# A change to a kernel

A Trainium2 kernel in Tile for eight cores. Each change is traced through the code before it is run; then its result is given, and at the end why.

## The inputs

From the reference program:

~~~python
D_MODEL = 1024
BATCH = 1
SEQ = 512
DEPTH = 1
ATTN_HEADS = 8
HEAD_DIM = 64
ATTN_WIDTH = ATTN_HEADS * HEAD_DIM
CONV_WIDTH = D_MODEL - ATTN_WIDTH
CONV_KERNEL = 31
D_FF = 2816
FFN_KERNEL = 3
BLOCK_Q = 128
IN_WIDTH = 3 * ATTN_WIDTH + 2 * CONV_WIDTH
EPS = 1e-6
MIX_WIDTH = D_MODEL
HG_HEADS = 4
HG_DK = 128
HG_DV = 128
HG_KEY_WIDTH = HG_HEADS * HG_DK
HG_VAL_WIDTH = HG_HEADS * HG_DV
HG_CHUNK = 64
ATT_HEADS = 8
ATT_KV_HEADS = 2
ATT_GROUP = ATT_HEADS // ATT_KV_HEADS
ATT_HD = 64
ATT_Q_WIDTH = ATT_HEADS * ATT_HD
ATT_KV_WIDTH = ATT_KV_HEADS * ATT_HD
WINDOW = 128
ATT_BLOCK = 128
HG_COLS = 2 * HG_KEY_WIDTH + 2 * HG_VAL_WIDTH
ATT_COLS = ATT_Q_WIDTH + 2 * ATT_KV_WIDTH
IN_COLS = HG_COLS + ATT_COLS
CONV_W = 3
_drawn_inputs = setup_float32
def setup_float32(seed=0):
    out = dict(first_inputs(seed))
    for name, value in second_inputs(seed + 1).items():
        if name != "x":
            out[name + "_2"] = value
    return out
def setup_float32(seed=0):
    import zlib
    import numpy as np
    out = dict(_drawn_inputs(seed))
    spreads = {}
    factors = {'norm1_g': 3.983,
     'q_norm_g': 8.0,
     'k_norm_g': 8.0,
     'conv_dw_b': 4.268,
     'conv_ln_g': 5.813,
     'conv_ln_b': 8.0,
     'norm2_g': 4.181,
     'ffn_dw_b': 8.0,
     'norm_mix_w_2': 3.323,
     'b_attn_2': 47.008,
     'hg_norm_w_2': 18.988,
     'sinks_2': 64.0,
     'norm_ffn_w_2': 12.406,
     'conv_b_2': 17.893,
     'final_norm_w_2': 22.957}
    for name, (base, spread) in spreads.items():
        noise = np.random.default_rng([zlib.crc32(name.encode()), seed]).standard_normal(out[name].shape)
        drawn = base * np.exp(spread * noise) if base else spread * noise
        out[name] = __import__('jax').numpy.asarray(drawn.astype(out[name].dtype))
    for name, factor in factors.items():
        out[name] = (out[name] * factor).astype(out[name].dtype)
    return out
def setup_inputs():
    return {k: jnp.asarray(v).astype(jnp.bfloat16) for k, v in setup_float32(0).items()}
~~~

## The kernel

This version passes the check below. Parts that the changes do not touch are left out, as marked.

~~~python
from contextlib import ExitStack
import concourse.bass as bass
from concourse import mybir
BF = mybir.dt.bfloat16
F32 = mybir.dt.float32
HF = mybir.dt.float16
ALU = mybir.AluOpType
ACTF = mybir.ActivationFunctionType
AX = mybir.AxisListType
ENG = mybir.EngineType
GROUPS = [list(range(8))]
EPS = 1e-6
NEG = -1.0e9
ALL8 = ("core_a", "core_b", "hbm")
TW = (128, 128, 96)
LO = slice(0, 64)
HI = slice(64, 128)
def input_shard_spec():
    return {
        "conv_dw_w": (None, None, ALL8),
        "conv_dw_b": (None, ALL8),
        "conv_ln_g": (None, ALL8),
        "conv_ln_b": (None, ALL8),
        "ffn_dw_w": (None, None, ALL8),
        "ffn_dw_b": (None, ALL8),
        "lb_logits_2": (None, ("core_a", "core_b")),
        "hg_norm_w_2": (None, "hbm"),
        "sinks_2": (None, ALL8),
        "w_gate_2": (None, None, ALL8),
        "w_up_2": (None, None, ALL8),
        "conv_w_2": (None, None, ALL8),
        "conv_b_2": (None, ALL8),
    }
def _dump(name, ap):
    pass
def kernel(tc, ins, outs):
    with tc.manual_schedule(engines={ENG.Activation, ENG.PE, ENG.DVE}):
        _body(tc, ins, outs)
def _body(tc, ins, outs):
# ... lines 40 to 42 left out
    vec = nc.vector
    pool = nc.gpsimd
    mm = nc.tensor.matmul
    def exchange(*pairs, **kw):
        with tc.collective(replica_groups=GROUPS, shared_outs=[d for d, _ in pairs], sems=len(pairs)) as cc:
            incs = [cc.remote_dma_broadcast_einops(d, s, remote_sem=m, **kw) for (d, s), m in zip(pairs, cc.sems)]
            for (d, _), m, inc in zip(pairs, cc.sems, incs):
                cc.wait_inc(m, inc, acquire=[d])
    def all_gather(*pairs):
        exchange(*pairs, repeat="R p f -> S p R f")
    def all_to_all(dst, src):
        exchange((dst, src), rearrange="R p S f -> S p R f")
    def after(dma, ins):
        tc.add_manual_dep(dma.ins, ins.ins.name,
                          mybir.DependencyInfo(mybir.DependencyClass.Sync, mybir.DependencyReason.DATA), reason="weights behind the exchange")
# ... lines 58 to 64 left out
    ):
        def bank(name):
            return pm.tile([128, 512], F32, name=name, tag="mm")
        def small(name):
            return pq.tile([128, 512], F32, name=name, tag="sm")
        def tbank(name, dt):
            return ptp.tile([128, 1024], dt, name=name, tag="tp")
        ph1 = ExitStack()
        w1 = ph1.enter_context(tc.sbuf_pool(name="w1", bufs=1))
        x_sb = w1.tile([128, 4, 1024], BF, name="x_sb")
        xv = ins["x"][0].rearrange("(t p) d -> p t d", p=128)
        for t in range(4):
            nc.sync.dma_start(out=x_sb[:, t, :], in_=xv[:, t, :])
        pid = nc.sync.partition_id()
        rg = pid // 2
# ... lines 80 to 82 left out
        vta = cst.tile([128, 128], BF, name="vta")
        vec.memset(vta[:], 0.0)
        vtb = cst.tile([32, 128], BF, name="vtb")
        vec.memset(vtb[:], 0.0)
        vtd = cst.tile([32, 128], BF, name="vtd")
# ... lines 88 to 92 left out
        vtg = cst.tile([8, 128], BF, name="vtg")
# ... lines 94 to 98 left out
        win = wts.tile([128, 8, 320], BF, name="win")
# ... lines 100 to 105 left out
        vtc = cst.tile([3, 128], BF, name="vtc")
# ... lines 107 to 109 left out
        wout = wts.tile([128, 8, 512], BF, name="wout", tag="wout")
        sp(out=wout[LO, :, :], in_=ins["w_out"][0][0:512, half].rearrange("(r p) c -> p r c", p=64))
        sp(out=wout[HI, :, :], in_=ins["w_out"][0][512:1024, half].rearrange("(r p) c -> p r c", p=64))
        wup = wts.tile([128, 8, 704], BF, name="wup", tag="wup")
        for i in range(2):
            sp(out=wup[:, :, i * 352:(i + 1) * 352],
               in_=ins["w_up"][0, :, bass.ds(pid * 352 + i * 2816, 352)].rearrange("(k p) c -> p k c", p=128))
        def load_down(t, src, j, gate):
            w = TW[j]
            d = sp(out=t[0:w, :, j, :], in_=src[:, half].rearrange("(r q) c -> q r c", q=352)[j * 128:j * 128 + w, :, :])
            if gate is not None:
                after(d, gate)
        xo = wk.tile([128, 512], BF, name="xo")
# ... lines 123 to 126 left out
        wdown = wts.tile([128, 8, 3, 512], BF, name="wdown", tag="wdown")
        def conv_vectors(t, base, wn, bn):
            for j, w in enumerate(TW):
                sp(out=t[base + 3 * j:base + 3 * j + 3, 0:w], in_=ins[wn][0, :, j * 128:j * 128 + w])
            sp(out=t[base + 9:base + 11, :], in_=ins[bn][0, 0:256].rearrange("(j p) -> j p", p=128))
            sp(out=t[base + 11:base + 12, 0:96], in_=ins[bn][:, 256:352])
# ... lines 133 to 138 left out
        bv = cst.tile([1, 64], BF, name="bv")
        sp(out=bv[:], in_=ins["b_attn_2"][:, bass.ds(kv * 64 + 640, 64)])
        sink_b = cst.tile([128, 1], BF, name="sink_b")
        sp(out=sink_b[:], in_=ins["sinks_2"][0:1, 0:1].broadcast_to([128, 1]))
        identf = cst.tile([128, 128], F32, name="identf")
# ... lines 144 to 146 left out
        mhalf = cst.tile([128, 4], F32, name="mhalf")
        pool.memset(mhalf[:], -0.5)
        wz = cst.tile([128, 512], BF, name="wz")
        vec.memset(wz[:], 0.0)
        onesf = cst.tile([128, 128], F32, name="onesf")
        vec.memset(onesf[:], 1.0)
        ones = cst.tile([128, 128], BF, name="ones")
        vec.memset(ones[:], 1.0)
        bd = cst.tile([128, 128], BF, name="bd")
# ... lines 156 to 158 left out
        hind = cst.tile([128, 2], F32, name="hind")
        vec.memset(hind[:], 0.0)
        vec.memset(hind[LO, 0:1], 1.0)
        vec.memset(hind[HI, 1:2], 1.0)
        eps_t = cst.tile([128, 1], F32, name="eps_t")
        vec.memset(eps_t[:], EPS)
        ident = cst.tile([128, 128], BF, name="ident")
        vec.tensor_copy(ident[:], identf[:])
        identh = cst.tile([128, 128], HF, name="identh")
        vec.tensor_copy(identh[:], identf[:])
        idst = cst.tile([128, 64], F32, name="idst")
        vec.tensor_copy(idst[LO, :], identf[LO, 0:64])
        vec.tensor_copy(idst[HI, :], identf[HI, 64:128])
        zer = cst.tile([128, 512], F32, name="zer")
        vec.memset(zer[:], 0.0)
        cpad = w1.tile([128, 544], HF, name="cpad")
        vec.memset(cpad[:], 0.0)
        msk1 = cst.tile([128, 128], BF, name="msk1")
        pool.memset(msk1[:], 0.0)
        pool.affine_select(out=msk1[:], in_=msk1[:], pattern=[[-1, 128]], compare_op=ALU.is_gt,
                           fill=NEG, base=0, channel_multiplier=1)
        msk2 = cst.tile([128, 256], BF, name="msk2")
        pool.memset(msk2[:], 0.0)
        pool.affine_select(out=msk2[:, 0:128], in_=msk2[:, 0:128], pattern=[[1, 128]], compare_op=ALU.is_gt,
                           fill=NEG, base=0, channel_multiplier=-1)
        pool.affine_select(out=msk2[:, 128:256], in_=msk2[:, 128:256], pattern=[[-1, 128]], compare_op=ALU.is_ge,
                           fill=NEG, base=0, channel_multiplier=1)
        tri = cst.tile([128, 128], F32, name="tri")
        pool.memset(tri[:], 1.0)
        pool.affine_select(out=tri[:], in_=tri[:], pattern=[[1, 128]], compare_op=ALU.is_ge,
                           fill=0.0, base=0, channel_multiplier=-1)
        pool.memset(tri[LO, 64:128], 0.0)
        def warm(n):
            ps = small("warm")
            for _ in range(n):
                mm(ps[:], lhsT=wz[:, 0:128], rhs=wz[:], start=True, stop=True)
        warm(8)
        va = cst.tile([128, 128], F32, name="va")
        vg = cst.tile([128, 8], F32, name="vg")
        ssq = w1.tile([128, 4], F32, name="ssq")
        junk = w1.tile([128, 1024], BF, name="junk", tag="sg3")
        junk2 = w1.tile([128, 1024], BF, name="junk2", tag="sg2")
        xg = w1.tile([128, 8, 512], HF, name="xg")
        xps = {}
        def x_transpose(h):
            for kq in range(2):
                xps[h, kq] = (bank("xps")[:].bitcast(BF) if h else tbank("xps", BF)[:]).rearrange("p (k r) -> p k r", k=4)
            for t in range(2):
                for k in range(8):
                    nc.tensor.transpose(xps[h, k // 4][:, k % 4, t * 128:(t + 1) * 128], x_sb[:, 2 * h + t, k * 128:(k + 1) * 128], ident[:])
        def x_gain(h):
            for k in range(8):
                o, i = xg[:, k, h * 256:(h + 1) * 256], xps[h, k // 4][:, k % 4, :]
                if k >= 4:
                    act(o, i, ACTF.Copy, scale=vg[:, k:k + 1])
                else:
                    vec.tensor_scalar(o, i, vg[:, k:k + 1], None, ALU.mult)
        act(junk2[:], x_sb[:, 0, :], ACTF.Square, accum_out=ssq[:, 0:1])
        x_transpose(0)
        tpg = bank("tpg")[:].bitcast(BF)
        nc.tensor.transpose(tpg[:, 0:8], vtg[:], ident[0:8, 0:8])
        vec.tensor_copy(vg[:], tpg[:, 0:8])
        x_gain(0)
        warm(1)
        x_transpose(1)
        tpa = small("tpa")[:].bitcast(BF)
        nc.tensor.transpose(tpa[:, 0:128], vta[:], ident[:])
        x_gain(1)
        act(junk2[:], x_sb[:, 2, :], ACTF.Square, accum_out=ssq[:, 2:3])
        act(junk2[:], x_sb[:, 1, :], ACTF.Square, accum_out=ssq[:, 1:2])
        vec.scalar_tensor_tensor(junk[:], x_sb[:, 3, :], 1.0, x_sb[:, 3, :], ALU.mult, ALU.mult, accum_out=ssq[:, 3:4])
        vec.tensor_copy(va[:], tpa[:, 0:128])
        def rsqrt(o, i, scale):
            act(o, i, ACTF.Ln, scale=scale, bias=eps_t[:])
            act(o, o, ACTF.Exp, scale=-0.5)
        def split(cols, name):
            hl = wk.tile([128, 2, cols.shape[1]], BF, name=name + "_hl", tag="hl", bufs=2)
            vec.tensor_copy(hl[:, 0, :], cols)
            vec.tensor_tensor(hl[:, 1, :], cols, hl[:, 0, :], ALU.subtract)
            return hl
        def lay(o, hl, t):
            for j in range(2):
                mm(o, lhsT=hl[:, j, t:t + 1].broadcast_to([128, o.shape[0]]), rhs=ident[:], start=(j == 0), stop=(j == 1))
        def spread(ps, hl):
            for t in range(4):
                lay(ps[:, t * 128:(t + 1) * 128], hl, t)
        warm(5)
        ab_ps = bank("ab_ps")
        rstd1 = w1.tile([128, 4], F32, name="rstd1")
        rsqrt(rstd1[:], ssq[:], 1.0 / 1024)
        nc.scalar.preload_act_table_set("sigmoid_and_others")
        rbd = split(rstd1[:], "rb1")
        rbp = small("rbp")
        rb1 = w1.tile([128, 512], F32, name="rb1")
        for k in range(8):
            if k == 7:
                spread(rbp, rbd)
            mm(ab_ps[:], lhsT=win[:, k, 0:128], rhs=xg[:, k, :], start=(k == 0), stop=(k == 7))
        vec.tensor_copy(rb1[:], rbp[:])
        cdg = w1.tile([128, 16, 64], BF, name="cdg")
        pool.tensor_tensor(cdg[:], idst[:].unsqueeze(1).broadcast_to([128, 16, 64]),
                           va[:, 10:26].unsqueeze(2).broadcast_to([128, 16, 64]), ALU.mult)
        def row_rstd(ss, name):
            r = wk.tile([128, 4], F32, name=name)
            pool.tensor_scalar(r[:], ss, 1.0 / 1024, EPS, ALU.mult, ALU.add)
            pool.tensor_tensor(r[:], r[:], mhalf[:], ALU.pow)
            return r
        qk_ps = bank("qk_ps")
        for k in range(8):
            mm(qk_ps[:], lhsT=win[:, k, 128:256], rhs=xg[:, k, :], start=(k == 0), stop=(k == 7))
        ab = w1.tile([128, 512], F32, name="ab")
        vec.tensor_tensor(ab[:], ab_ps[:], rb1[:], ALU.mult)
        def sigmoid_exp(o, i):
            act(o, i, ACTF.Exp, scale=-1.0)
            act(o, o, ACTF.Ln, bias=1.0)
            act(o, o, ACTF.Exp, scale=-1.0)
        sgb = w1.tile([64, 512], F32, name="sgb")
        act(sgb[:], ab[HI, :], ACTF.Sigmoid)
        nc.scalar.preload_act_table_set("natural_log_exp_and_others")
        vec.tensor_tensor(cpad[LO, 30:542], ab[LO, :], sgb[:], ALU.mult)
        vec.tensor_copy(cpad[HI, 29:541], cpad[LO, 30:542])
        qk = w1.tile([128, 512], F32, name="qk")
        vec.tensor_tensor(qk[:], qk_ps[:], rb1[:], ALU.mult)
        vc = cst.tile([128, 3], F32, name="vc")
        tpc = tbank("tpc", BF)
        nc.tensor.transpose(tpc[:, 0:3], vtc[:], ident[0:3, 0:3])
        vec.tensor_copy(vc[:], tpc[:, 0:3])
        qks = w1.tile([128, 512], BF, name="qks")
        act(qks[:], qk[:], ACTF.Square)
        cv_ps = bank("cv_ps")
        def conv_taps(taps):
            for i in taps:
                for h in range(2):
                    mm(cv_ps[h * 64:h * 64 + 64, 0:256], lhsT=cdg[:, i, :], rhs=cpad[:, 2 * i + h * 256:2 * i + h * 256 + 256],
                       start=(i == 0), stop=(i == 15))
        warm(4)
        conv_taps(range(10))
        qss = small("qss")
        mm(qss[:], lhsT=bd[:], rhs=qks[:], start=True, stop=True)
        conv_taps(range(10, 16))
        v_ps = bank("v_ps")
        def values(ts):
            for t in ts:
                for k in range(8):
                    mm(v_ps[:, t * 64:(t + 1) * 64], lhsT=xg[:, k, t * 128:(t + 1) * 128],
                       rhs=win[:, k, 256:320], start=(k == 0), stop=(k == 7))
        values(range(2))
        warm(4)
        qr = w1.tile([128, 512], F32, name="qr")
        act(qr[:], qss[:], ACTF.Ln, scale=1.0 / 64, bias=eps_t[:])
        act(qr[:], qr[:], ACTF.Exp, scale=-0.5)
        nc.scalar.preload_act_table_set("sigmoid_and_others")
        cvo = w1.tile([128, 256], F32, name="cvo")
        vec.tensor_scalar(cvo[:], cv_ps[:, 0:256], vc[:, 0:1], None, ALU.add)
        csq = w1.tile([128, 256], F32, name="csq")
        pool.tensor_tensor(csq[:], cvo[:], cvo[:], ALU.mult)
        qkn = w1.tile([128, 512], HF, name="qkn")
        vec.scalar_tensor_tensor(qkn[:], qk[:], va[:, 8:9], qr[:], ALU.mult, ALU.mult)
        qT = qkn[LO, :]
        kT = w1.tile([64, 512], HF, name="kT")
        vec.tensor_copy(kT[:], qkn[HI, :])
        zt, zcol = [None] * 4, (128, 0, 0, 0)
        def z_block(i):
            w = 128 * (i + 1)
            zt[i] = bank("z") if i else zt[1]
            z = zt[i][:, 0:w] if i else zt[1][:, 256:384]
            mm(z, lhsT=qT[:, i * 128:(i + 1) * 128], rhs=kT[:, 0:w], start=True, stop=False)
            mm(z[:, w - 128:w], lhsT=ident[:], rhs=msk1[:], start=False, stop=True)
            return z
        st_ps = small("st_ps")
        for c in range(2):
            mm(st_ps[:, c:4:2], lhsT=cvo[:, c * 128:(c + 1) * 128], rhs=hind[:], start=True, stop=True)
            mm(st_ps[:, 4 + c:8:2], lhsT=csq[:, c * 128:(c + 1) * 128], rhs=hind[:], start=True, stop=True)
        st = w1.tile([128, 8], F32, name="st")
        vec.tensor_copy(st[:], st_ps[:, 0:8])
        st_all = w1.tile([128, 8, 8], F32, name="st_all")
        zs, sgs, prs, aws, awTs, tpws = {}, {}, {}, {}, {}, {}
        for i in (3, 2, 1, 0):
            zs[i] = z_block(i)
        values(range(2, 4))
        all_gather((st_all[:], st[:]))
        for i in (3, 2, 1, 0):
            w = 128 * (i + 1)
            sgs[i] = w1.tile([128, w], F32, name="sg%d" % i, tag="sg%d" % i)
            act(sgs[i][:], zs[i], ACTF.Sigmoid, scale=-0.125)
            prs[i] = w1.tile([128, w + 1], F32, name="pr%d" % i)
            pool.memset(prs[i][:, w:w + 1], 1.0)
            aws[i] = w1.tile([128, w], HF, name="aw%d" % i)
        v1 = w1.tile([128, 4, 64], HF, name="v1")
        for t in range(4):
            act(v1[:, t, :], v_ps[:, t * 64:(t + 1) * 64], ACTF.Copy, scale=rstd1[:, t:t + 1])
        def sb_scan(i):
            w = 128 * (i + 1)
            vec.tensor_tensor_scan(prs[i][:, 0:w][:, ::-1], sgs[i][:, ::-1], zer[:, 0:w], 1.0, ALU.mult, ALU.add)
        def sb_diff(i, eng):
            w = 128 * (i + 1)
            eng.tensor_tensor(aws[i][:], prs[i][:, 1:w + 1], prs[i][:, 0:w], ALU.subtract)
        at_ps = bank("at_ps")
        ln_ps = bank("ln_ps")
        def av_turn(i):
            w = 128 * (i + 1)
            tpws[i] = tp = tbank("tpw", HF)
            for j in range(i + 1):
                nc.tensor.transpose(tp[:, j * 128:(j + 1) * 128], aws[i][:, j * 128:(j + 1) * 128], identh[:])
            awTs[i] = w1.tile([128, w], HF, name="awT%d" % i)
            act(awTs[i][:], tp[:, 0:w], ACTF.Copy)
        def av_sum(i):
            for j in range(i + 1):
                mm(at_ps[LO, i * 128:(i + 1) * 128], lhsT=v1[:, j, :], rhs=awTs[i][:, j * 128:(j + 1) * 128],
                   start=(j == 0), stop=(j == i))
        def ln_spread(s, lg):
            for t in range(4):
                p, c = t // 2 * 64, s * 256 + t % 2 * 128
                lay(ln_ps[p:p + 64, c:c + 128], lg, t)
        warm(4)
        sb_scan(3)
        ms = w1.tile([128, 8], F32, name="ms")
        got_stats = vec.tensor_reduce(ms[:], st_all[:].rearrange("p r c -> p c r"), axis=AX.X, op=ALU.add)
        load_down(wdown, ins["w_down"][0], 0, got_stats)
        msq = w1.tile([128, 4], F32, name="msq")
        vec.scalar_tensor_tensor(msq[:], ms[:, 0:4], 1.0 / (512 * 512), ms[:, 0:4], ALU.mult, ALU.mult)
        vec.scalar_tensor_tensor(msq[:], ms[:, 4:8], 1.0 / 512, msq[:], ALU.mult, ALU.subtract)
        vec.tensor_scalar(msq[:], msq[:], 0.0, EPS, ALU.max, ALU.add)
        lrs = w1.tile([128, 4], F32, name="lrs")
        pool.tensor_tensor(lrs[:], msq[:], mhalf[:], ALU.pow)
        mean = w1.tile([128, 4], F32, name="mean")
        vec.tensor_scalar(mean[:], ms[:, 0:4], 1.0 / 512, None, ALU.mult)
        lgm = split(mean[:], "lgm")
        sb_diff(3, vec)
        ln_spread(0, lgm)
        av_turn(3)
        warm(2)
        av_sum(3)
        warm(4)
        sb_scan(2)
        sb_diff(2, pool)
        sb_scan(1)
        sb_diff(1, vec)
        lx = w1.tile([128, 256], F32, name="lx")
        lgr = split(lrs[:], "lgr")
        ln_spread(1, lgr)
        sb_scan(0)
        sb_diff(0, vec)
        vec.tensor_tensor(lx[:], cvo[:], ln_ps[:, 0:256], ALU.subtract)
        vec.tensor_tensor(lx[:], lx[:], ln_ps[:, 256:512], ALU.mult)
        sgc = w1.tile([128, 256], F32, name="sgc")
        lxa = w1.tile([128, 256], F32, name="lxa")
        av_turn(2)
        av_turn(1)
        warm(1)
        av_sum(2)
        av_turn(0)
        av_sum(1)
        warm(1)
        av_sum(0)
        act(sgc[:], lx[:], ACTF.Sigmoid, scale=vc[:, 1:2], bias=vc[:, 2:3])
        vec.tensor_scalar(lxa[:], lx[:], vc[:, 1:2], vc[:, 2:3], ALU.mult, ALU.add)
        pay1 = wk.tile([128, 8, 128], HF, name="pay1")
        p1 = pay1[:].rearrange("p (r s) t -> p r s t", s=2)
        a4 = at_ps[LO, :].rearrange("p (r t) -> p r t", r=4)
        act(p1[LO, :, 0, :], a4, ACTF.Copy)
        for h in range(2):
            p = slice(h * 64, h * 64 + 64)
            vec.tensor_tensor(p1[HI, 2 * h:2 * h + 2, 0, :], lxa[p].rearrange("p (r t) -> p r t", r=2),
                              sgc[p].rearrange("p (r t) -> p r t", r=2), ALU.mult)
        vec.tensor_copy(p1[:, :, 1, :], p1[:, :, 0, :])
        _dump("pay1", pay1[:])
        ph1.close()
        mx = wk.tile([128, 8, 128], HF, name="mx1")
        all_to_all(mx[:], pay1[:])
        def scaled(xt, gcol, name):
            t = wk.tile([128, 4, 128], F32, name=name, tag="xresg", bufs=2)
            for k in range(4):
                act(t[:, k, :], xt[:, k, :], ACTF.Copy, scale=vb[:, gcol + k:gcol + k + 1])
            return t
        vb = cst.tile([128, 32], F32, name="vb")
        tpb = tbank("tpb", BF)
        nc.tensor.transpose(tpb[:, 0:32], vtb[:], ident[0:32, 0:32])
        act(vb[:], tpb[:, 0:32], ACTF.Copy)
        xoT = wk.tile([128, 4, 128], F32, name="xoT", tag="xres", bufs=3)
        tpo = tbank("tpo", BF)
        for k in range(4):
            nc.tensor.transpose(tpo[:, k * 128:(k + 1) * 128], xo[:, k * 128:(k + 1) * 128], ident[:])
        act(xoT[:].rearrange("p k t -> p (k t)"), tpo[:, 0:512], ACTF.Copy)
        xog = scaled(xoT, 0, "xog")
        def f32c(name, shape):
            return cst.tile(list(shape), F32, name=name)
        nc.scalar.preload_act_table_set("silu_and_others")
        warm(6)
        def residual(bk, res, resg, gcol, name, dt, first):
            xn = wk.tile([128, 4, 128], F32, name=name, tag="xres", bufs=3)
            sq = wk.tile([128, 4, 128], BF, name=name + "_sq", tag="n_sq")
            ss = small(name + "_ss")
            pays, evs = [], []
            for q in range(4):
                n = 64 + q // 3
                pays.append(wk.tile([128, n], F32, name=name + "_p%d" % q, tag="n_p%d" % q))
                evs.append(wk.tile([128, 8, n], F32, name=name + "_e%d" % q, tag="n_e%d" % q, bufs=2))
            e16 = [t[:].bitcast(dt) for t in evs]
            def pay(q):
                vec.scalar_tensor_tensor(pays[q][:].bitcast(dt)[:, 0:128], bk[q][:, 0:128], vb[:, gcol + q:gcol + q + 1],
                                         resg[:, q, :], ALU.mult, ALU.add)
            def plain(q):
                vec.tensor_tensor(xn[:, q, :], bk[q][:, 0:128], res[:, q, :], ALU.add)
                act(sq[:, q, :], xn[:, q, :], ACTF.Square)
            def sums(q):
                mm(ss[:, 0:1], lhsT=sq[:, q, :], rhs=ones[:, 0:1], start=(q == 0), stop=(q == 3))
            with tc.collective(replica_groups=GROUPS, shared_outs=[t[:] for t in evs], sems=4) as cc:
                def send(q):
                    return cc.remote_dma_broadcast_einops(evs[q][:], pays[q][:], remote_sem=cc.sems[q], repeat="R p f -> S p R f")
# ... lines 469 to 488 left out
        def row_sums(sv, name):
            s4 = wk.tile([128, 4], F32, name=name + "_s4")
            vec.tensor_tensor(s4[:], sv[:, 0:8:2], sv[:, 1:8:2], ALU.add)
            return row_rstd(s4[:], name + "_rs")
        def hblk(evs, n):
            q, c = n // 2, n % 2
            return c * 4 + q, evs[q][:, c:8:2, 0:128]
        marks_op = {}
        def out_proj(w, m, name):
            bk = []
            for d in range(4):
                ps = bank(name + "_ps")
                for r in range(8):
                    i = mm(ps[:, 0:128], lhsT=w[:, r, d * 128:(d + 1) * 128], rhs=m[:, r, :], start=(r == 0), stop=(r == 7))
                    marks_op.setdefault(name, i)
                bk.append(ps)
            return bk
        def up_part(ps, wu, evs, lo, w, steps):
            for n in steps:
                b, h = hblk(evs, n)
                i = mm(ps[0:w].rearrange("p (r t) -> p r t", r=4), lhsT=wu[:, b, lo:lo + w], rhs=h, start=(n == 0), stop=(n == 7))
            return i
        def ffn_head(wu, name, heads):
            def first(evs, j):
                heads.append(bank(name + "_g%d" % j))
                up_part(heads[j], wu, evs, j * 128, 128, range(2))
            return first
        def ffn(heads, evs, sums, wu, wd, vv, vbase, name, dt):
            marks = {}
            def up(lo, w, nm):
                ps = bank(name + nm)
                up_part(ps, wu, evs, lo, w, range(8))
                return ps[0:w]
            gs, as_, s2s, rcs = {}, {}, {}, {}
            tapc = lambda j, t: vv[0:TW[j], vbase + 3 * j + t:vbase + 3 * j + t + 1]
            def gate_a(j, ps, by):
                w = TW[j]
                gs[j] = g = wk.tile([128, 514], F32, name=name + "_g", tag="ffn_g", bufs=3)
                pool.memset(g[:, 0:2], 0.0)
                vec.tensor_tensor(g[0:w, 2:514], ps, by[0:w, :], ALU.mult)
                as_[j] = a0 = wk.tile([128, 512], F32, name=name + "_a0", tag="ffn_a", bufs=3)
                act(a0[0:w], g[0:w, 2:514], ACTF.Identity, scale=tapc(j, 2), bias=vv[0:w, vbase + 9 + j:vbase + 10 + j])
            def gate_b(j):
                w = TW[j]
                g, a0 = gs[j], as_[j]
                vec.scalar_tensor_tensor(a0[0:w], g[0:w, 1:513], tapc(j, 1), a0[0:w], ALU.mult, ALU.add)
                vec.scalar_tensor_tensor(a0[0:w], g[0:w, 0:512], tapc(j, 0), a0[0:w], ALU.mult, ALU.add)
                s = wk.tile([128, 512], F32, name=name + "_s", tag="ffn_s", bufs=2)
                act(s[0:w], a0[0:w], ACTF.Silu)
                s2 = wk.tile([128, 512], F32, name=name + "_s2", tag="ffn_s2", bufs=3)
                pool.tensor_tensor(s2[0:w], s[0:w], rb[0:w, :], ALU.mult)
                s2s[j] = s2
            def val(j, ps):
                w = TW[j]
                pay = wk.tile([128, 8, 128], dt, name=name + "_pay%d" % j, tag="f_pay%d" % j)
                pv = pay[0:w].rearrange("p (r s) t -> p r s t", s=2)
                r4 = lambda a: a.rearrange("p (r t) -> p r t", r=4)
                vec.tensor_tensor(pv[:, :, 0, :], r4(ps), r4(s2s[j][0:w]), ALU.mult)
                marks["pay%d" % j] = vec.tensor_copy(pv[:, :, 1, :], pv[:, :, 0, :])
                rc = wk.tile([128, 8, 128], dt, name=name + "_rc%d" % j, tag="f_rc%d" % j)
                all_to_all(rc[0:w], pay[0:w])
                rcs[j] = rc
# ... lines 551 to 554 left out
            rs = row_sums(sums, name)
            rbd = split(rs[:], name)
            rbps = small(name + "_rbp")
            spread(rbps, rbd)
            rb = wk.tile([128, 512], F32, name=name + "_rb", tag="rb")
            act(rb[:], rbps[:], ACTF.Copy)
# ... lines 561 to 572 left out
            val(2, u2)
            bk = [bank(name + "_d%d" % d) for d in range(4)]
            for j in range(3):
                for d in range(4):
                    for r in range(8):
                        mm(bk[d][:, 0:128], lhsT=wd[0:TW[j], r, j, d * 128:(d + 1) * 128], rhs=rcs[j][0:TW[j], r, :],
                           start=(j == 0 and r == 0), stop=(j == 2 and r == 7), skip_group_check=True)
            return bk, marks
        bk1 = out_proj(wout, mx, "x1")
        heads1 = []
        x1, e1, sums1 = residual(bk1, xoT, xog, 0, "x1", HF, ffn_head(wup, "f1", heads1))
        _dump("x1", x1[:])
        x1g = scaled(x1, 4, "x1g")
        for j in (1, 2):
            load_down(wdown, ins["w_down"][0], j, gates[0])
        win2 = wts.tile([128, 8, 640], BF, name="win2")
        for lo, off, n in ((128, rg * 128 + 512, 128), (256, pid * 64 + 2048, 64), (320, kv * 64 + 2560, 64)):
            after(sp(out=win2[:, :, lo:lo + n], in_=ins["w_in_2"][0][:, bass.ds(off, n)].rearrange("(k p) c -> p k c", p=128)), gates[0])
        bkf, mk1 = ffn(heads1, e1, sums1, wup, wdown, vb, 16, "f1", HF)
        w2 = ins["w_in_2"][0]
        def load_win2(gate, *parts):
            for lo, off, n in parts:
                after(sp(out=win2[:, :, lo:lo + n], in_=w2[:, bass.ds(off, n)].rearrange("(k p) c -> p k c", p=128)), gate)
# ... lines 596 to 599 left out
        def proj2(e2, lo, n, ps, steps):
            for s in steps:
                b, h = hblk(e2, s)
                marks[lo] = mm(ps.rearrange("p (r t) -> p r t", r=4), lhsT=win2[:, b, lo:lo + n], rhs=h, start=(s == 0), stop=(s == 7))
        hf_ps = bank("hf_ps")
        qk2_ps = bank("qk2_ps")
        def mixer_head(e2, j, q=0):
            proj2(e2, 256 if j else 128, 128, (qk2_ps if j else hf_ps)[:], range(2 * q, 2 * q + 2))
        x2, e2, sums2 = residual(bkf, x1, x1g, 4, "x2", HF, mixer_head)
        _dump("x2", x2[:])
        load_win2(gates[1], (0, rg * 128, 128), (384, pid * 64 + 1536, 64))
        ph2 = ExitStack()
        w2p = ph2.enter_context(tc.sbuf_pool(name="w2p", bufs=1, reuse_waits="tile"))
        def f32t(name, shape=(128, 512), tag=None):
            return w2p.tile(list(shape), F32, name=name, tag=tag or name)
        nc.scalar.preload_act_table_set("natural_log_exp_and_others")
        vd = f32c("vd", (128, 32))
        tpd = bank("tpd")[:].bitcast(BF)
        nc.tensor.transpose(tpd[:, 0:32], vtd[:], ident[0:32, 0:32])
        vec.tensor_copy(vd[:], tpd[:, 0:32])
# ... lines 620 to 623 left out
        oml = f32c("oml", (128, 1))
        pool.tensor_scalar(oml[:], lb[:], -1.0, 1.0, ALU.mult, ALU.add)
        nml = f32c("nml", (128, 1))
        pool.tensor_scalar(nml[:], oml[:], -1.0, None, ALU.mult)
        sink = f32c("sink", (128, 1))
        act(sink[:], sink_b[:], ACTF.Copy)
        qb8 = f32c("qb8", (128, 1))
        pool.tensor_scalar(qb8[:], vd[:, 15:16], 0.125, None, ALU.mult)
        bvp = bank("bvp")
        mm(bvp[:, 0:64], lhsT=ones[0:1, :], rhs=bv[:], start=True, stop=True)
        bvb = f32c("bvb", (128, 64))
        act(bvb[:], bvp[:, 0:64], ACTF.Copy)
        vbl = w2p.tile([128, 4, 2, 128], HF, name="vbl")
# ... lines 637 to 641 left out
        s42 = f32t("s42", (128, 4))
        vec.tensor_tensor(s42[:], sums2[:, 0:8:2], sums2[:, 1:8:2], ALU.add)
        rs2 = f32t("rs2", (128, 4))
        rsqrt(rs2[:], s42[:], 1.0 / 1024)
        rbd2 = split(rs2[:], "m")
        rb2ps = small("rb2ps")
        spread(rb2ps, rbd2)
        mixer_head(e2, 1, 2)
        mixer_head(e2, 1, 3)
# ... lines 651 to 660 left out
        kk = f32t("kk")
        pool.tensor_scalar(kk[:], sf[:], nml[:], oml[:], ALU.mult, ALU.add)
        q2 = w2p.tile([64, 512], HF, name="q2")
        vec.tensor_scalar(q2[:], qks2[LO, :], 0.125, qb8[LO, :], ALU.mult, ALU.add)
        k2 = w2p.tile([64, 512], HF, name="k2")
        vec.tensor_scalar(k2[:], qks2[HI, :], vd[HI, 15:16], None, ALU.add)
        vn = w2p.tile([128, 4, 192], HF, name="vn")
        vn_ps = [bank("vn_ps0"), bank("vn_ps1")]
        vcol = lambda t: vn_ps[t // 2][:, (t % 2) * 192:(t % 2) * 192 + 192]
        for t in range(4):
            if t == 2:
                zb = [bank("z2a"), bank("z2b")]
                for i in range(4):
                    z = zb[i // 2][:, (i % 2) * 256:(i % 2) * 256 + 256]
                    lo = 0 if i else 128
                    mm(z[:, lo:256], lhsT=q2[:, i * 128:(i + 1) * 128], rhs=k2[:, i * 128 - 128 + lo:i * 128 + 128], start=True, stop=False)
                    mm(z[:, lo:256], lhsT=ident[:], rhs=msk2[:, lo:256], start=False, stop=True)
            for s in range(8):
                q, c = s // 2, s % 2
# ... lines 680 to 693 left out
        cb = f32t("cb", (128, 8, 64))
        vec.tensor_tensor_scan(cb[:].rearrange("p i l -> p (i l)"), lnf[:], zer[:], 0.0, ALU.add, ALU.add)
        gp_ps = bank("gp_ps")
        for n in range(4):
            for h in range(2):
                b, a = hblk(e2, 4 * h + n)
                mm(gp_ps[h * 64:h * 64 + 64, :].rearrange("p (r t) -> p r t", r=4), lhsT=win2[:, b, 384:448], rhs=a, start=(n == 0), stop=(n == 3))
        hq_ps = bank("hq_ps")
        proj2(e2, 0, 128, hq_ps[:], range(4))
        bc = f32t("bc", (128, 8, 64))
# ... lines 704 to 719 left out
        kt = w2p.tile([128, 512], BF, name="kt")
        vec.tensor_tensor(kt[:], kk[:], en[:], ALU.mult)
        tpk = tbank("tpk", BF)
        for t in range(4):
            nc.tensor.transpose(tpk[:, t * 128:(t + 1) * 128], kt[:, t * 128:(t + 1) * 128], ident[:])
        proj2(e2, 0, 128, hq_ps[:], range(4, 8))
        p2 = f32t("p2", (128, 4, 256))
        def sink_exp(i):
            lo = 0 if i else 128
            act(p2[:, i, lo:256], zb[i // 2][:, (i % 2) * 256 + lo:(i % 2) * 256 + 256], ACTF.Exp, bias=nm[:, i:i + 1], accum_out=sm[:, i:i + 1])
        gs2 = f32t("gs2", tag="hfs")
        act(gs2[HI, :], gp_ps[LO, :], ACTF.Copy)
        gs = f32t("gs")
        vec.tensor_tensor(gs[HI, :], gp_ps[HI, :], gs2[HI, :], ALU.add)
        sink_exp(0)
        kn = w2p.tile([128, 4, 128], BF, name="kn")
        act(kn[:].rearrange("p t c -> p (t c)"), tpk[:, 0:512], ACTF.Copy)
        pool.tensor_tensor(gs[HI, :], gs[HI, :], rb2[HI, :], ALU.mult)
        hu = [bank("hu0")[:], tbank("hu1", BF)[:].bitcast(F32)]
        for h in range(2):
            hv = hu[h].rearrange("p (v i) -> p i v", i=8)
            for t in range(4):
                mm(hv[:, 2 * t:2 * t + 2, :], lhsT=kn[:, t, :], rhs=vbl[:, t, :, h * 64:(h + 1) * 64], start=True, stop=True)
        for i in range(1, 4):
            sink_exp(i)
        act(es[:], nm[:], ACTF.Exp, bias=sink[:])
        T = w2p.tile([128, 128, 8], BF, name="T")
        qt = w2p.tile([128, 512], BF, name="qt")
        for h in range(2):
            vec.tensor_tensor_scan(T[:, h * 64:(h + 1) * 64, :].rearrange("p v i -> p (v i)"), hu[h],
                                   ger[:].rearrange("p v i -> p (v i)"), 0.0, ALU.add, ALU.mult)
            if h == 0:
                vec.scalar_tensor_tensor(qt[:], hq_ps[:], 128.0 ** -0.5, rbe[:], ALU.mult, ALU.mult)
        sc_ps = bank("sc_ps")
        for t in range(4):
            mm(sc_ps[:, t * 128:(t + 1) * 128], lhsT=kt[:, t * 128:(t + 1) * 128], rhs=qt[:, t * 128:(t + 1) * 128], start=True, stop=True)
        warm(6)
        sgl = f32t("sgl")
        sigmoid_exp(sgl[HI, :], gs[HI, :])
        pool.tensor_tensor(sgl[HI, :], sgl[HI, :], gs[HI, :], ALU.mult)
        vec.tensor_tensor(rd[:], sm[:], es[:], ALU.add)
        vec.reciprocal(rd[:], rd[:])
        scm = w2p.tile([128, 4, 128], BF, name="scm")
        vec.tensor_tensor(scm[:], sc_ps[:].rearrange("p (t c) -> p t c", t=4), tri[:].unsqueeze(1).broadcast_to([128, 4, 128]), ALU.mult)
        o_ps = bank("o_ps")
        for t in range(4):
            mm(o_ps[:, t * 128:(t + 1) * 128], lhsT=vn[:, t, 0:128], rhs=scm[:, t, :], start=True, stop=False)
            for i in (2 * t, 2 * t + 1):
                if i:
                    mm(o_ps[:, i * 64:(i + 1) * 64], lhsT=T[:, :, i - 1], rhs=qt[:, i * 64:(i + 1) * 64], start=False, stop=(i == 2 * t + 1))
        pb = w2p.tile([128, 4, 256], HF, name="pb")
        for i in (1, 3, 0, 2):
            lo = 0 if i else 128
            if i % 2:
                act(pb[:, i, lo:256], p2[:, i, lo:256], ACTF.Copy, scale=rd[:, i:i + 1])
            else:
                vec.tensor_scalar(pb[:, i, lo:256], p2[:, i, lo:256], rd[:, i:i + 1], None, ALU.mult)
        vec.tensor_tensor(vn[:, :, 128:192], vn[:, :, 128:192], bvb[:].unsqueeze(1).broadcast_to([128, 4, 64]), ALU.add)
        osq = w2p.tile([128, 512], BF, name="osq")
        act(osq[:], o_ps[:], ACTF.Square)
        tp2 = tbank("tp2", HF)
        for i in range(4):
            for c in range(0 if i else 128, 256, 128):
                nc.tensor.transpose(tp2[:, i * 256 + c:i * 256 + c + 128], pb[:, i, c:c + 128], identh[:])
        so_ps = small("so_ps")
        mm(so_ps[:], lhsT=ones[:], rhs=osq[:], start=True, stop=True)
        orr = f32t("orr", tag="qks2")
        act(orr[HI, :], so_ps[HI, :], ACTF.Ln, scale=1.0 / 128, bias=eps_t[HI, :])
        act(orr[HI, :], orr[HI, :], ACTF.Exp, scale=-0.5)
        pT = w2p.tile([128, 1024], HF, name="pT")
        vec.tensor_copy(pT[:, 128:512], tp2[:, 128:512])
        vec.tensor_copy(pT[:, 512:1024], tp2[:, 512:1024])
        a2_ps = bank("a2_ps")
        for i in range(4):
            lo = 0 if i else 128
            for c in range(lo, 256, 128):
                mm(a2_ps[LO, i * 128:(i + 1) * 128], lhsT=vn[:, i - 1 + c // 128, 128:192], rhs=pT[:, i * 256 + c:i * 256 + c + 128],
# ... lines 797 to 799 left out
        pay2 = wk.tile([128, 8, 128], BF, name="pay2")
# ... lines 801 to 807 left out
        wout2 = wts.tile([128, 8, 512], BF, name="wout2", tag="wout")
        wo2 = ins["w_out_2"][0]
        first = marks[256]
        after(sp(out=wout2[HI, :, :], in_=wo2[0:512, half].rearrange("(r p) c -> p r c", p=64)), first)
        after(sp(out=wout2[LO, :, :], in_=wo2[512:1024, half].rearrange("(r p) c -> p r c", p=64)), first)
        wup2 = wts.tile([128, 8, 704], BF, name="wup2", tag="wup")
        for i, nm_ in enumerate(("w_gate_2", "w_up_2")):
            after(sp(out=wup2[:, :, i * 352:(i + 1) * 352], in_=ins[nm_][0].rearrange("(k p) c -> p k c", p=128)), first)
        wdown2 = wts.tile([128, 8, 3, 512], BF, name="wdown2", tag="wdown")
        for j in range(3):
            load_down(wdown2, ins["w_down_2"][0], j, first)
        m2 = wk.tile([128, 8, 128], BF, name="m2")
        all_to_all(m2[:], pay2[:])
        x2g = scaled(x2, 8, "x2g")
        nc.scalar.preload_act_table_set("silu_and_others")
        warm(6)
        bk3 = out_proj(wout2, m2, "x3")
        heads2 = []
# ... lines 826 to 829 left out
        x4 = wk.tile([128, 4, 128], F32, name="x4", tag="xres", bufs=3)
        sq4 = wk.tile([128, 4, 128], BF, name="sq4", tag="n_sq")
        y4 = wk.tile([128, 4, 128], BF, name="y4")
        ss4 = small("ss4")
        nc.scalar.preload_act_table_set("natural_log_exp_and_others")
        yrs = [wk.tile([128, 128], BF, name="yr%d" % q) for q in range(4)]
        yes = [wk.tile([128, 8, 128], BF, name="ye%d" % q, tag="n_e%d" % q, bufs=2) for q in range(4)]
        ysum = wk.tile([128, 1], F32, name="ysum")
        ysums = wk.tile([128, 8, 1], F32, name="ysums")
        def y_part(q):
            vec.scalar_tensor_tensor(y4[:, q, :], bk4[q][:, 0:128], vb[:, 12 + q:13 + q], x3g[:, q, :], ALU.mult, ALU.add)
            tp = tbank("tpy", BF)
            nc.tensor.transpose(tp[:, 0:128], y4[:, q, :], ident[:])
            if q % 2:
                act(yrs[q][:], tp[:, 0:128], ACTF.Copy)
            else:
                vec.tensor_copy(yrs[q][:], tp[:, 0:128])
        def x4_part(q):
            vec.tensor_tensor(x4[:, q, :], bk4[q][:, 0:128], x3[:, q, :], ALU.add)
            act(sq4[:, q, :], x4[:, q, :], ACTF.Square)
            mm(ss4[:, 0:1], lhsT=sq4[:, q, :], rhs=ones[:, 0:1], start=(q == 0), stop=(q == 3))
        for q in range(4):
# ... lines 852 to 856 left out
        rsf = wk.tile([128, 4], F32, name="rsf")
        vec.tensor_tensor(rsf[:], ysums[:, 0:8:2, 0], ysums[:, 1:8:2, 0], ALU.add)
        rsqrt(rsf[:], rsf[:], 1.0 / 1024)
        ov = out[0].rearrange("(r p) (c q f) -> q p r c f", p=128, c=2, q=4)
        for q in range(4):
            yo = wk.tile([128, 8, 128], BF, name="yo%d" % q, tag="f_yo%d" % q)
            for r in range(4):
                if r < 3:
                    vec.tensor_scalar(yo[:, 2 * r:2 * r + 2, :], yes[q][:, 2 * r:2 * r + 2, :], rsf[:, r:r + 1], None, ALU.mult)
                else:
                    act(yo[:, 2 * r:2 * r + 2, :], yes[q][:, 2 * r:2 * r + 2, :], ACTF.Copy, scale=rsf[:, r:r + 1])
            for c in range(2):
                (sp if c else qd)(out=ov[q, :, :, c, :], in_=yo[:, c:8:2, :])
~~~

## The check

Each version is built for the chip and then run in the instruction-level simulator with its race detector on. The run must end, and the outputs must be finite and agree with the reference within bounds. A version can fail by a data race, a semaphore race, a deadlock, NaN or inf, wrong values, a read of memory that it has not written, or a refusal by the build. The simulator fills memory that was never written with NaN and refuses most reads of bytes that still belong to an earlier tile. Tile gives a tile its slot at its first write; tiles of one tag take their slots in the order in which the code first writes them, while other ready work may be reordered; a deadlock over slots is found when the kernel is built. The race detector takes semaphore waits and drains, with what follows from them, as order. Queue order serves between TensorE's matmuls and transposes, except in the row-tile case below; on another engine it does not order a compute instruction's write after an earlier compute instruction's read, whatever the distance. It also counts as data races, when nothing orders them, two engines on one PSUM bank and 32-partition quadrant, reads included; two matmuls from different row tiles of one tiling mode into one bank and quadrant; and two Pool instructions in which different Q7 cores both read or both write the same 16 partitions, the cores being counted from each operand's start partition. A wait on an engine's compute instruction covers its earlier compute instructions. Most reads of SBUF or PSUM bytes last written under another tensor's name are refused, padding included.

## Change 1, to the kernel above

~~~diff
--- before.py
+++ after.py
@@ -192,7 +192,7 @@
             ps = small("warm")
             for _ in range(n):
                 mm(ps[:], lhsT=wz[:, 0:128], rhs=wz[:], start=True, stop=True)
-        warm(8)
+        warm(6)
         va = cst.tile([128, 128], F32, name="va")
         vg = cst.tile([128, 8], F32, name="vg")
         ssq = w1.tile([128, 4], F32, name="ssq")
@@ -214,19 +214,20 @@
                 else:
                     vec.tensor_scalar(o, i, vg[:, k:k + 1], None, ALU.mult)
         act(junk2[:], x_sb[:, 0, :], ACTF.Square, accum_out=ssq[:, 0:1])
-        x_transpose(0)
         tpg = bank("tpg")[:].bitcast(BF)
         nc.tensor.transpose(tpg[:, 0:8], vtg[:], ident[0:8, 0:8])
         vec.tensor_copy(vg[:], tpg[:, 0:8])
+        x_transpose(0)
         x_gain(0)
         warm(1)
         x_transpose(1)
-        tpa = small("tpa")[:].bitcast(BF)
+        tpa = tbank("tpa", BF)
         nc.tensor.transpose(tpa[:, 0:128], vta[:], ident[:])
         x_gain(1)
-        act(junk2[:], x_sb[:, 2, :], ACTF.Square, accum_out=ssq[:, 2:3])
         act(junk2[:], x_sb[:, 1, :], ACTF.Square, accum_out=ssq[:, 1:2])
-        vec.scalar_tensor_tensor(junk[:], x_sb[:, 3, :], 1.0, x_sb[:, 3, :], ALU.mult, ALU.mult, accum_out=ssq[:, 3:4])
+        vec.scalar_tensor_tensor(junk[:], x_sb[:, 2, :], 1.0, x_sb[:, 2, :], ALU.mult, ALU.mult, accum_out=ssq[:, 2:3])
+        junk3 = w1.tile([128, 1024], BF, name="junk3", tag="sg1")
+        pool.scalar_tensor_tensor(junk3[:], x_sb[:, 3, :], 1.0, x_sb[:, 3, :], ALU.mult, ALU.mult, accum_out=ssq[:, 3:4])
         vec.tensor_copy(va[:], tpa[:, 0:128])
         def rsqrt(o, i, scale):
             act(o, i, ACTF.Ln, scale=scale, bias=eps_t[:])
@@ -251,9 +252,8 @@
         rbp = small("rbp")
         rb1 = w1.tile([128, 512], F32, name="rb1")
         for k in range(8):
-            if k == 7:
-                spread(rbp, rbd)
             mm(ab_ps[:], lhsT=win[:, k, 0:128], rhs=xg[:, k, :], start=(k == 0), stop=(k == 7))
+        spread(rbp, rbd)
         vec.tensor_copy(rb1[:], rbp[:])
         cdg = w1.tile([128, 16, 64], BF, name="cdg")
         pool.tensor_tensor(cdg[:], idst[:].unsqueeze(1).broadcast_to([128, 16, 64]),
@@ -302,8 +302,6 @@
                 for k in range(8):
                     mm(v_ps[:, t * 64:(t + 1) * 64], lhsT=xg[:, k, t * 128:(t + 1) * 128],
                        rhs=win[:, k, 256:320], start=(k == 0), stop=(k == 7))
-        values(range(2))
-        warm(4)
         qr = w1.tile([128, 512], F32, name="qr")
         act(qr[:], qss[:], ACTF.Ln, scale=1.0 / 64, bias=eps_t[:])
         act(qr[:], qr[:], ACTF.Exp, scale=-0.5)
@@ -326,16 +324,20 @@
             mm(z[:, w - 128:w], lhsT=ident[:], rhs=msk1[:], start=False, stop=True)
             return z
         st_ps = small("st_ps")
-        for c in range(2):
-            mm(st_ps[:, c:4:2], lhsT=cvo[:, c * 128:(c + 1) * 128], rhs=hind[:], start=True, stop=True)
-            mm(st_ps[:, 4 + c:8:2], lhsT=csq[:, c * 128:(c + 1) * 128], rhs=hind[:], start=True, stop=True)
+        def stats(s, src):
+            for c in range(2):
+                mm(st_ps[:, 4 * s + c:4 * s + 4:2], lhsT=src[:, c * 128:(c + 1) * 128], rhs=hind[:], start=True, stop=True)
+        stats(0, cvo)
+        values(range(1))
+        zs = {3: z_block(3)}
+        stats(1, csq)
+        for i in (2, 1, 0):
+            zs[i] = z_block(i)
+        values(range(1, 4))
         st = w1.tile([128, 8], F32, name="st")
         vec.tensor_copy(st[:], st_ps[:, 0:8])
         st_all = w1.tile([128, 8, 8], F32, name="st_all")
-        zs, sgs, prs, aws, awTs, tpws = {}, {}, {}, {}, {}, {}
-        for i in (3, 2, 1, 0):
-            zs[i] = z_block(i)
-        values(range(2, 4))
+        sgs, prs, aws, awTs, tpws = {}, {}, {}, {}, {}
         all_gather((st_all[:], st[:]))
         for i in (3, 2, 1, 0):
             w = 128 * (i + 1)
@@ -357,7 +359,7 @@
         ln_ps = bank("ln_ps")
         def av_turn(i):
             w = 128 * (i + 1)
-            tpws[i] = tp = tbank("tpw", HF)
+            tpws[i] = tp = tbank("tpw", HF)[:] if i else bank("tpw")[:].bitcast(HF)
             for j in range(i + 1):
                 nc.tensor.transpose(tp[:, j * 128:(j + 1) * 128], aws[i][:, j * 128:(j + 1) * 128], identh[:])
             awTs[i] = w1.tile([128, w], HF, name="awT%d" % i)
@@ -369,47 +371,43 @@
         def ln_spread(s, lg):
             for t in range(4):
                 p, c = t // 2 * 64, s * 256 + t % 2 * 128
-                lay(ln_ps[p:p + 64, c:c + 128], lg, t)
+                lay(ln_ps[p:p + 64, c:c + 128], lg, 4 * s + t)
         warm(4)
         sb_scan(3)
+        sb_diff(3, pool)
         ms = w1.tile([128, 8], F32, name="ms")
         got_stats = vec.tensor_reduce(ms[:], st_all[:].rearrange("p r c -> p c r"), axis=AX.X, op=ALU.add)
         load_down(wdown, ins["w_down"][0], 0, got_stats)
+        mr = w1.tile([128, 8], F32, name="mr")
         msq = w1.tile([128, 4], F32, name="msq")
-        vec.scalar_tensor_tensor(msq[:], ms[:, 0:4], 1.0 / (512 * 512), ms[:, 0:4], ALU.mult, ALU.mult)
+        vec.tensor_scalar(mr[:, 0:4], ms[:, 0:4], 1.0 / 512, None, ALU.mult)
+        vec.tensor_tensor(msq[:], mr[:, 0:4], mr[:, 0:4], ALU.mult)
         vec.scalar_tensor_tensor(msq[:], ms[:, 4:8], 1.0 / 512, msq[:], ALU.mult, ALU.subtract)
         vec.tensor_scalar(msq[:], msq[:], 0.0, EPS, ALU.max, ALU.add)
-        lrs = w1.tile([128, 4], F32, name="lrs")
-        pool.tensor_tensor(lrs[:], msq[:], mhalf[:], ALU.pow)
-        mean = w1.tile([128, 4], F32, name="mean")
-        vec.tensor_scalar(mean[:], ms[:, 0:4], 1.0 / 512, None, ALU.mult)
-        lgm = split(mean[:], "lgm")
-        sb_diff(3, vec)
-        ln_spread(0, lgm)
+        vec.tensor_tensor(mr[:, 4:8], msq[:], mhalf[:], ALU.pow)
+        lmr = split(mr[:], "lmr")
+        ln_spread(0, lmr)
+        ln_spread(1, lmr)
+        sb_scan(2)
+        sb_diff(2, pool)
         av_turn(3)
         warm(2)
         av_sum(3)
         warm(4)
-        sb_scan(2)
-        sb_diff(2, pool)
         sb_scan(1)
-        sb_diff(1, vec)
         lx = w1.tile([128, 256], F32, name="lx")
-        lgr = split(lrs[:], "lgr")
-        ln_spread(1, lgr)
-        sb_scan(0)
-        sb_diff(0, vec)
         vec.tensor_tensor(lx[:], cvo[:], ln_ps[:, 0:256], ALU.subtract)
         vec.tensor_tensor(lx[:], lx[:], ln_ps[:, 256:512], ALU.mult)
+        sb_scan(0)
+        sb_diff(1, vec)
+        sb_diff(0, vec)
         sgc = w1.tile([128, 256], F32, name="sgc")
         lxa = w1.tile([128, 256], F32, name="lxa")
         av_turn(2)
         av_turn(1)
-        warm(1)
+        av_turn(0)
         av_sum(2)
-        av_turn(0)
         av_sum(1)
-        warm(1)
         av_sum(0)
         act(sgc[:], lx[:], ACTF.Sigmoid, scale=vc[:, 1:2], bias=vc[:, 2:3])
         vec.tensor_scalar(lxa[:], lx[:], vc[:, 1:2], vc[:, 2:3], ALU.mult, ALU.add)
~~~

### Trace

1. Hunks in order.
 - `warm(8)` becomes `warm(6)`; tag `sm`.
 - The `tpg` transpose and `vg` copy move ahead of `x_transpose(0)`; tags `mm`, `tp`.
 - `tpa` moves from tag `sm` to tag `tp`.
 - Squares: column 1 stays on ACT, column 2 goes to VectorE, column 3 to Pool with new `junk3`, tag `sg1`.
 - `spread(rbp, rbd)` moves behind the eight `ab_ps` matmuls.
 - `values(range(2)); warm(4)` is removed; the statistics become `stats(s, src)`, interleaved with z blocks and values.
 - `av_turn(0)` uses an `mm` bank instead of `tp`.
 - `ln_spread` indexes `4 * s + t` into one split, `lmr`, of `mr` [128, 8]; the power moves to VectorE.
 - Scans, differences and transposes are reordered; two `warm(1)` go.

2. Gains. `x_gain(0)` reads `vg`, written by `vec.tensor_copy(vg[:], tpg[:, 0:8])`, still ahead of it. The first `mm` tile is now written before the first two `tp` tiles, but these are different tags. Within `mm` the order stays `tpg`, `xps[1,0]`, `xps[1,1]`, `ab_ps`. Closed.

3. `tpa = tbank("tpa", BF)` is a [128, 1024] tile written at columns 0:128 and read there by `va`. If tag `tp` has two slots, `xps[0,0]` and `xps[0,1]` hold them. Does PE then wait on something behind itself? The slot frees after `x_gain(0)`, which reads transposes already issued and `vg`. No PE instruction after `tpa` is needed. The next `tp` tile, `tpc`, waits for the same kind of release. Closed.

4. Squares. Columns 0 to 3 of `ssq` are written by ACT, ACT, VectorE and Pool, each once, before `rsqrt(rstd1[:], ssq[:], ...)`. Row tile t goes with column t in all four, so no column is missing or swapped. `junk3` is 1024 × 2 = 2048 bytes; `sg1` later holds `sgs[1]`, 256 × 4 = 1024 bytes. The slot grows by 1024 bytes; the total cannot be formed. `sgs[1]` is fully written by ACT before the scan reads it, so no byte of `junk3` is read under the new name. Its first write waits for the Pool instruction's release, which depends only on `x_sb`.

5. Is the Pool operation legal? `pool.scalar_tensor_tensor(junk3[:], x_sb[:, 3, :], 1.0, x_sb[:, 3, :], ALU.mult, ALU.mult, accum_out=ssq[:, 3:4])` has all operands in SBUF, so the rule that GpSimd cannot touch PSUM is respected. Partitions start at 0 in every operand, so each Q7 core serves its own sixteen. The printed Pool instructions are `tensor_tensor`, `tensor_scalar`, `memset` and `affine_select`; none has `accum_out`. The Trainium skill does not say whether Pool's form has an accumulator output. This stays open as a possible build refusal, without a line that establishes one.

6. `spread` after the loop. `rbp` is a separate `sm` bank, and `rbd` comes from `rstd1`. Each `lay` opens and closes its two-matmul group before the next. No interleaving with `ab_ps` remains. `rb1` is still copied after. Closed.

7. Statistics. With s=0: c=0 writes columns 0,2 and c=1 writes 1,3 from `cvo`. With s=1: 4,6 and 5,7 from `csq`. These match the old `c:4:2` and `4 + c:8:2`. `start=True` on each clears bits, not data, on the Trainium skill's PSUM page, and nothing accumulates on them, so the four results stay. `vec.tensor_copy(st[:], st_ps[:, 0:8])` follows all four. If `sm` has one slot, `st_ps` waits for `qss`, released by the `qr` Ln on ACT; no `warm` comes between `stats(0)` and the copy to ask for the held slot. Closed.

8. Values. `range(1)` then `range(1, 4)` gives t = 0, 1, 2, 3 once each, eight matmuls per group, each group complete before another starts in `v_ps`. z groups lie in other banks. For z0, `zt[1][:, 256:384]` shares z1's bank, and z1's two matmuls are finished in PE order before z0's start clears bits. `zs` holds 3, then 2, 1, 0 before the sigmoid loop. The first reads of `v_ps` by `v1` follow all values.

9. Bank slots in `mm`. First writes run `cv_ps`, `v_ps`, z3, z2, z1, then `ln_ps`, `at_ps`, and `tpw` of turn 0. The pool's depth is left out. `cv_ps` is released by `cvo` before z3. The z banks are released by sigmoids, `v_ps` by the `v1` copies; those ACT instructions precede `awT` copies and need only matmuls already issued. `ln_ps` is first written before `at_ps`, and neither needs a release that follows it. Turn 0's new tile needs only such an old slot, as do its neighbours. With `tp`, turns 3, 2, 1 need at most two slots once turn 3 is copied out. No cycle appears.

10. Turn 0's view: `bank("tpw")[:].bitcast(HF)` turns 512 F32 into 1024 half values; columns 0:128 are written by one transpose and read by `act(awTs[i][:], tp[:, 0:w], ACTF.Copy)`. Its 128 elements are even and aligned, so the two-slot transpose writes land where addressed. For other i, `tbank(...)[:]` is an access pattern, sliced alike. Closed.

11. Layer norm. `mr[:, 0:4]` is sum/512, and `msq` is its square. Then `msq` becomes sum2/512 minus that, clamped at 0 plus EPS, and `mr[:, 4:8]` gets power -0.5 through `mhalf`, written by Pool's memset of all four columns. The argument is at least 1e-6, so no NaN. Old formula: sums squared over 512 squared; the same number. Power on VectorE is a new engine for that operation; both inputs are SBUF and start at partition 0. The skill does not list it as excluded.

12. Split and spread. `split(mr[:], "lmr")` makes [128, 2, 8]. s=0, t=0..3 reads columns 0..3 (mean); s=1, t=0 reads 4, t=3 reads 7 (reciprocal deviation). `ln_ps` columns 0:256 hold the mean and 256:512 the factor, as `lx` uses them. Tag `hl` grows to 32 bytes per slot before padding; each split writes both halves before `lay` reads. With two buffers, `lmr` reuses a slot whose readers were earlier spreads.

13. Scans. VectorE order is scan 3, reduce, split, scan 2, scan 1, `lx`, scan 0, differences 1 and 0. Pool takes differences 3 and 2, each following its scan by dependency; `prs[i][:, w:w+1]` is set by Pool beforehand. PE does turn 3, sum 3, turns 2, 1, 0, sums 2, 1, 0. VectorE's `lx` waits on `ln_spread(1)`, which PE issues before turn 3, so that wait closes no cycle with PE's turns. `awTs` is keyed by i, and each sum closes its columns. `at_ps` is read after sum 0.

14. No lost write, stale name, bank conflict or slot cycle was found. The riskiest new access is Pool's square with `accum_out=ssq[:, 3:4]`; its bytes and order close with `rsqrt(rstd1[:], ssq[:], 1.0 / 1024)` reading after all four columns. Its legality is the only open point, ahead of VectorE's power. The forecast is a pass, with a build refusal as the leading alternative.

Verdict before the run: it passes the check (chance of passing: 60 in 100).

### Result

The version was refused by the build.

~~~text
ValueError: I-305: Engine Pool is invalid for TensorScalarPtr instruction. Must be DVE. A scalar_tensor_tensor runs only on the Vector engine (DVE), and the compiler refuses the program. Use nc.vector.scalar_tensor_tensor
~~~

## Trying a fix

The message, I-305, refuses a scalar_tensor_tensor, named TensorScalarPtr, on Pool and requires DVE. Change 1 adds the only printed one, `pool.scalar_tensor_tensor(junk3[:], x_sb[:, 3, :], ...)`, when it moves the square of row tile 3 off VectorE. Step 5 suspected this line for its `accum_out`; the message refuses the instruction itself, whatever its outputs. The repair has to supply `ssq[:, 3:4]` from a legal engine before `rsqrt(rstd1[:], ssq[:], 1.0 / 1024)`. VectorE already does so for column 2 with the same form. A Pool product into the BF tile `junk3` and a separate reduction would need a second instruction and sum squares rounded to BF. On VectorE, `junk` serves again, so `junk3` can go.

~~~diff
--- before.py
+++ after.py
@@ -227,6 +227,5 @@
         act(junk2[:], x_sb[:, 1, :], ACTF.Square, accum_out=ssq[:, 1:2])
         vec.scalar_tensor_tensor(junk[:], x_sb[:, 2, :], 1.0, x_sb[:, 2, :], ALU.mult, ALU.mult, accum_out=ssq[:, 2:3])
-        junk3 = w1.tile([128, 1024], BF, name="junk3", tag="sg1")
-        pool.scalar_tensor_tensor(junk3[:], x_sb[:, 3, :], 1.0, x_sb[:, 3, :], ALU.mult, ALU.mult, accum_out=ssq[:, 3:4])
+        vec.scalar_tensor_tensor(junk[:], x_sb[:, 3, :], 1.0, x_sb[:, 3, :], ALU.mult, ALU.mult, accum_out=ssq[:, 3:4])
         vec.tensor_copy(va[:], tpa[:, 0:128])
         def rsqrt(o, i, scale):
~~~

The replaced line is the one the kernel had for column 3 before the change, so it builds. Two VectorE writes of `junk` now follow each other, as the ACT squares do on `junk2`, and Tile orders them. Slot `sg1` returns to its old 1024 bytes. What may still be hidden is the power on VectorE and the PSUM slots of the moved tiles, `tpa` and turn 0's `tpw`; both look closed, so a pass is likely. Chance of passing: 82 in 100.

The patched version stopped with an error in the simulator.

~~~text
concourse.bass_interp.WorkerFailure: Worker process crashed during simulation: 2 (exit code 1), 3 (exit code 1), 4 (exit code 1), 5 (exit code 1), 8 (exit code 1)
Worker 2 raised NotImplementedError: DVE TensorTensor wait:S[DVE_88]>=49 out=[dt.float32@mr_511_set+4:[[8, 128], [1, 4]]] in=[dt.float32@msq_512_set:[[4, 128], [1, 4]], dt.float32@mhalf_183_set:[[4, 128], [1, 4]]] op=AluOpType.pow  update:S[DVE_88]++1 layer=timed_kernel: pow has no VectorE implementation on trn2 (neuron-cc rejects it); use GpSimd
(The other workers' errors are in this exception's `raised`, and on stderr.)
~~~

### A second try, on top of the first

The first fault is gone: the build accepts the square on VectorE, and a second fault that it hid now shows. The message names a DVE TensorTensor with `op=AluOpType.pow`, output `mr` at offset 4, inputs `msq` and `mhalf`, and says that pow has no VectorE implementation on trn2. That is `vec.tensor_tensor(mr[:, 4:8], msq[:], mhalf[:], ALU.pow)`, which change 1 put in place of the Pool power into `lrs`; step 12's split reads it. The repair can supply those four columns from Pool before `split(mr[:], "lmr")`, keeping the single split. `row_rstd` already runs the same power on Pool. Step 11 passed the new engine as not excluded. No other printed pow is on VectorE; the other workers' errors are not shown in the message.

~~~diff
--- before.py
+++ after.py
@@ -384,5 +384,5 @@
         vec.scalar_tensor_tensor(msq[:], ms[:, 4:8], 1.0 / 512, msq[:], ALU.mult, ALU.subtract)
         vec.tensor_scalar(msq[:], msq[:], 0.0, EPS, ALU.max, ALU.add)
-        vec.tensor_tensor(mr[:, 4:8], msq[:], mhalf[:], ALU.pow)
+        pool.tensor_tensor(mr[:, 4:8], msq[:], mhalf[:], ALU.pow)
         lmr = split(mr[:], "lmr")
         ln_spread(0, lmr)
~~~

Pool ran this power on the same inputs before the change; only the output is now a slice of `mr`, still from partition 0. Tile makes Pool wait for `msq` and the split wait for Pool. Pool's earlier difference 3 needs only scan 3, which VectorE issues before, so no cycle arises. The rest past the statistics has not been shown to run: the moved scans and turn 0's `mm` bank remain the risk. Chance of passing: 87 in 100.

The patched version passed the check.

The run confirms that both power and square pass once VectorE takes the square and Pool the power; the patched version was not run on a chip. The two patches together cure both faults for the check and give up Pool's square and VectorE's power. ScalarE could take the square too, by `ACTF.Square`. "Pool's earlier difference 3 needs only scan 3" is false: it also reads `prs[i][:, w:w+1]`, set by Pool's memset.

## Why change 1 failed

Two rules decide the case, the first taken from the build's message and the second from the simulator's. The build takes a `scalar_tensor_tensor` on the Vector engine alone; shapes, memory and order play no part. Whether `accum_out` on Pool would be refused as well is not run. The simulator has no VectorE power for trn2 and sends it to GpSimd.

Before the change each instruction stood on the engine that has it: the square of row tile 3 ran through `vec`, and the power ran through `pool` into `lrs`. The first refusal came from the build, so the second could not show until it was gone.

On a chip. The build refuses this version, so no program exists and nothing reaches a chip.

The trace in hindsight. Step 5 met the right line and asked whether the operation is legal, then narrowed the question to "none has `accum_out`" and left it open; step 14 forecast a pass over it. The engine's right to the instruction itself was assumed once PSUM and start partitions were clear. The step's own list of printed Pool instructions, `tensor_tensor`, `tensor_scalar`, `memset` and `affine_select`, contains no `scalar_tensor_tensor` with or without an accumulator, while every other printed one runs on `vec`. That was strong evidence, though not the rule.

Step 11 accepted the power on VectorE because it was not listed as excluded. That was an argument from silence, and the first try's run refuted it. The printed code gave the same kind of evidence: before the change, both printed uses of `ALU.pow`, in `row_rstd` and for `lrs`, were on Pool. The patched version puts it back there.

Step 12 said that `lmr` reuses an `hl` slot. In this version only `split(rstd1[:], "rb1")` comes before it, and `hl` has `bufs=2`, so `lmr` is the second tile of the tag and needs no reuse. The slip did not touch the verdict.

To carry over. When a change moves an instruction to another engine, check that this engine has that very instruction and that very operation, apart from where its operands lie: a `scalar_tensor_tensor` belongs on the Vector engine only, and on trn2 `ALU.pow` has no VectorE implementation, so a `tensor_tensor` with it belongs on Pool.
